# A change to a kernel

A Trainium2 kernel in Tile for eight cores. Each change is traced through the code before it is run; then its result is given, and at the end why.

## The inputs

From the reference program:

~~~python
D_MODEL = 2048
BATCH = 1
SEQ = 128
DEPTH = 1
DEC_BATCH = 1
DEC_SEQ = 256
PAST_LEN = 128
GRID_W = 64
HEAD_SIZE = 64
D_A = 2048
N_HEADS_A = D_A // HEAD_SIZE
D_B = 2048
R_DECAY = 96
R_ICLR = 96
N_DIR = 2
RMS_EPS = 1e-6
GN_EPS = HEAD_SIZE * 1e-5
N_SHIFTED = 3 * D_A + N_DIR * (R_DECAY + R_ICLR)
D_IN = N_SHIFTED + D_A + 4 * D_B + 2 * D_MODEL
kernel_name = "hybrid_rwkv7_shortconv_diffusion_step"
_drawn_inputs = setup_float32
def setup_float32(seed: int = 0) -> dict:
    key = jax.random.key(0)
    ks = jax.random.split(key, 26)
    f32 = jnp.float32
    def nrm(k, shape, s):
        return s * jax.random.normal(k, shape, f32)
    def uni(k, shape, lo, hi):
        return jax.random.uniform(k, shape, f32, lo, hi)
    L, H, N = DEPTH, N_HEADS_A, HEAD_SIZE
    return {
        "x_prompt": nrm(ks[0], (BATCH, SEQ, D_MODEL), 1.0),
        "x_sample": nrm(ks[1], (DEC_BATCH, DEC_SEQ, D_MODEL), 1.0),
        "state_wkv_fwd": nrm(ks[2], (DEC_BATCH, L, H, N, N), 0.5),
        "state_wkv_bwd": nrm(ks[3], (DEC_BATCH, L, H, N, N), 0.5),
        "c": nrm(ks[4], (DEC_BATCH, D_MODEL), 1.0),
        "c_ctx": nrm(ks[5], (D_MODEL,), 1.0),
        "ada_w": nrm(ks[6], (L, D_MODEL, 3 * D_MODEL), 0.5 * D_MODEL ** -0.5),
        "ada_b": nrm(ks[7], (L, 3 * D_MODEL), 0.02),
        "norm_g": 1.0 + nrm(ks[8], (L, D_MODEL), 0.02),
        "w_in": nrm(ks[9], (L, D_MODEL, D_IN), D_MODEL ** -0.5),
        "mu_prev": uni(ks[10], (L, N_SHIFTED), 0.0, 0.5),
        "mu_next": uni(ks[11], (L, N_SHIFTED), 0.0, 0.5),
        "w0": uni(ks[12], (L, N_DIR, D_A), -4.0, -0.5),
        "w2": nrm(ks[13], (L, N_DIR, R_DECAY, D_A), 0.3 * R_DECAY ** -0.5),
        "a0": nrm(ks[14], (L, N_DIR, D_A), 0.1),
        "a2": nrm(ks[15], (L, N_DIR, R_ICLR, D_A), R_ICLR ** -0.5),
        "k_k": 0.85 + nrm(ks[16], (L, D_A), 0.05),
        "k_a": 1.0 + nrm(ks[17], (L, D_A), 0.05),
        "r_k": nrm(ks[18], (L, H, N), 0.1),
        "lnx_g": 1.0 + nrm(ks[19], (L, D_A), 0.02),
        "lnx_b": nrm(ks[20], (L, D_A), 0.01),
        "conv_w": nrm(ks[21], (L, 3, D_B), 3 ** -0.5),
        "w_out_a": nrm(ks[22], (L, D_A, D_MODEL), D_A ** -0.5),
        "w_out_b": nrm(ks[23], (L, D_B, D_MODEL), D_B ** -0.5),
        "w_o": nrm(ks[24], (L, D_MODEL, D_MODEL), D_MODEL ** -0.5),
        "final_g": 1.0 + nrm(ks[25], (D_MODEL,), 0.02),
    }
def setup_float32(seed=0):
    import zlib
    import numpy as np
    out = dict(_drawn_inputs(seed))
    spreads = {}
    factors = {'state_wkv_fwd': 6.576,
     'state_wkv_bwd': 6.235,
     'lnx_g': 8.0,
     'lnx_b': 8.0,
     'final_g': 2.718}
    for name, (base, spread) in spreads.items():
        noise = np.random.default_rng([zlib.crc32(name.encode()), seed]).standard_normal(out[name].shape)
        drawn = base * np.exp(spread * noise) if base else spread * noise
        out[name] = __import__('jax').numpy.asarray(drawn.astype(out[name].dtype))
    for name, factor in factors.items():
        out[name] = (out[name] * factor).astype(out[name].dtype)
    return out
def setup_inputs():
    return {k: jnp.asarray(v).astype(jnp.bfloat16) for k, v in setup_float32(0).items()}
~~~

## The kernel

This version passes the check below. Parts that the changes do not touch are left out, as marked.

~~~python
import math
import ml_dtypes
import numpy as np
import concourse.bass as bass
from concourse import mybir
BF = mybir.dt.bfloat16
F32 = mybir.dt.float32
ALU = mybir.AluOpType
ACT = mybir.ActivationFunctionType
GROUPS = [list(range(8))]
AX = ("core_a", "core_b", "hbm")
D = 2048
DA = 2048
R_LORA = 96
N_SHIFT = 3 * DA + 4 * R_LORA
NP_T = 128
T = 384
TP = 388
HP = 392
GN_EPS = 64e-5
RMS_EPS = 1e-6
def input_shard_spec():
# ... lines 23 to 71 left out
    ident = np.eye(128, dtype=np.float32)
# ... lines 73 to 78 left out
        for hp in range(2):
# ... lines 80 to 87 left out
def kernel(tc, ins, outs):
    nc = tc.nc
    V, A, P, TE, SY = nc.vector, nc.scalar, nc.gpsimd, nc.tensor, nc.sync
    from contextlib import ExitStack
    es = ExitStack()
    with es:
        cst = es.enter_context(tc.sbuf_pool(name="cst", bufs=1))
        wp = es.enter_context(tc.sbuf_pool(name="wp", bufs=4))
        sb = es.enter_context(tc.sbuf_pool(name="sb", bufs=1))
        wk = es.enter_context(tc.sbuf_pool(name="wk", bufs=2))
        pz = es.enter_context(tc.psum_pool(name="pz", bufs=3))
        pw = es.enter_context(tc.psum_pool(name="pw", bufs=4))
        pt = es.enter_context(tc.psum_pool(name="pt", bufs=1))
        w_in = ins["w_in"]
        ada_w = ins["ada_w"]
        last_load = []
        def load_w(src_ap, name):
            t = wp.tile([128, 16, 256], BF, name="w", tag="w")
            last_load.append(SY.dma_start(out=t[:], in_=src_ap.rearrange("(k p) c -> p k c", p=128)))
            return t
        def load_in(col0, name):
            return load_w(w_in[0, :, bass.ds(pid * 256 + col0, 256)], name)
        c_np, m_np, s_np = _constants()
        ib = cst.tile([128, 256], BF, name="ib")
        crow = wk.tile([32, 128], BF, name="crow", tag="c", bufs=3)
        x_nat = sb.tile([128, 3, D], BF, name="x_nat", tag="A")
        SY.dma_start(out=crow[0:16, :], in_=ins["c_ctx"][:].rearrange("(a b) -> a b", b=128))
        A.dma_start(out=crow[16:32, :], in_=ins["c"][0, :].rearrange("(a b) -> a b", b=128))
        SY.dma_start(out=x_nat[:, 0, :], in_=ins["x_prompt"][0])
        SY.dma_start(out=x_nat[:, 1:3, :], in_=ins["x_sample"][0].rearrange("(t p) c -> p t c", p=128))
        pid = SY.partition_id()
        A.dma_start(out=ib[:], in_=nc.inline_tensor(c_np, name="cst_ident")[:])
        ident = ib[:, 0:128]
        bones = ib[:, 128:256]
        prow = wk.tile([128, 128], BF, name="prow", tag="c", bufs=3)
        prow2 = wk.tile([128, 128], BF, name="prow2", tag="c", bufs=3)
        P.memset(prow[:], 0.0)
        P.memset(prow2[:], 0.0)
        r0 = 0
        rows = {}
        def add_rows(dst, keys, ap, n):
            nonlocal r0
            SY.dma_start(out=dst[r0 : r0 + n, 0 : ap.shape[-1]], in_=ap)
            step = n // len(keys)
            for i, key in enumerate(keys):
                rows[key] = r0 + i * step
            r0 += n
        def vec(ap):
            return ap.rearrange("(a b) -> a b", b=128)
        add_rows(prow, ["ng"], vec(ins["norm_g"][0, :]), 16)
        for j in range(3):
            add_rows(prow, [f"adab{j}"], vec(ins["ada_b"][0, bass.ds(pid * 256 + j * D, 256)]), 2)
        early = r0
        aw_sh = load_w(ada_w[0, :, bass.ds(pid * 256, 256)], "aw0")
        aw_sc = load_w(ada_w[0, :, bass.ds(pid * 256 + D, 256)], "aw1")
        w_da = wk.tile([128, 16, 48], BF, name="w_da", tag="f", bufs=4)
        SY.dma_start(
            out=w_da[:],
            in_=w_in[0, :, bass.ds(pid * 48 + 3 * DA, 48)].rearrange("(k p) c -> p k c", p=128),
        )
        for g in range(3):
            add_rows(prow, [f"mup{g}"], vec(ins["mu_prev"][0, bass.ds(pid * 256 + g * DA, 256)]), 2)
            add_rows(prow, [f"mun{g}"], vec(ins["mu_next"][0, bass.ds(pid * 256 + g * DA, 256)]), 2)
        add_rows(prow, ["mupd"], ins["mu_prev"][:, bass.ds(pid * 48 + 3 * DA, 48)], 1)
        add_rows(prow, ["mund"], ins["mu_next"][:, bass.ds(pid * 48 + 3 * DA, 48)], 1)
        late = r0
        wz_k = load_in(DA, "wk")
        wz_r = load_in(0, "wr")
        held = last_load[-2:]
        w2t = cst.tile([48, 2, 2, 256], BF, name="w2t")
        a2t = cst.tile([48, 2, 2, 256], BF, name="a2t")
        for d in range(2):
            held.append(SY.dma_start(out=w2t[:, d], in_=ins["w2"][0, d].rearrange("(h p) c -> p h c", p=48)))
            held.append(SY.dma_start(out=a2t[:, d], in_=ins["a2"][0, d].rearrange("(h p) c -> p h c", p=48)))
        for d in range(2):
            add_rows(prow2, [f"w0{d}"], vec(ins["w0"][0, d, :]), 2)
            add_rows(prow2, [f"a0{d}"], vec(ins["a0"][0, d, :]), 2)
        add_rows(prow2, ["kk"], vec(ins["k_k"][0, :]), 2)
        add_rows(prow2, ["ka"], vec(ins["k_a"][0, :]), 2)
# ... lines 167 to 172 left out
        sel12 = cst.tile([12, 6, 128], BF, name="sel12")
        SY.dma_start(out=sel12[:].rearrange("p a f -> p (a f)"), in_=nc.inline_tensor(s_np, name="cst_sel")[:])
        wz_v = load_in(2 * DA, "wv")
        cm = cst.tile([128, 1216], BF, name="cm")
        SY.dma_start(out=cm[:], in_=nc.inline_tensor(m_np, name="cst_masks")[:])
        s0 = cst.tile([64, 2, 4, 64], BF, name="s0")
        SY.dma_start(out=s0[:, 0], in_=ins["state_wkv_fwd"][0, 0].rearrange("h i j -> i h j"))
        SY.dma_start(out=s0[:, 1], in_=ins["state_wkv_bwd"][0, 0].rearrange("h i j -> i h j"))
        scan_m = cst.tile([128, 390], F32, name="scan_m")
# ... lines 182 to 189 left out
        cols = cst.tile([128, 128], F32, name="cols")
        def transpose_cols(src, n, dst):
            ps = pt.tile([128, n], BF, name="ps_cols", tag="t")
            TE.transpose(ps[:], src, ident[0:n, 0:n])
            V.tensor_copy(dst, ps[:])
        ccol = cst.tile([128, 32], F32, name="ccol")
        transpose_cols(crow[:], 32, ccol[:])
        I32 = mybir.dt.int32
        def rsqrt(dst, x, shape, nm):
            y = wk.tile(shape, F32, name=nm + "_y", tag="rq_y")
            a = wk.tile(shape, F32, name=nm + "_a", tag="rq_a")
            V.tensor_scalar(y[:].bitcast(I32), x.bitcast(I32), -0.5, 1597463007.0, op0=ALU.mult, op1=ALU.add)
            for it in range(2):
                V.scalar_tensor_tensor(a[:], y[:], -0.5, y[:], op0=ALU.mult, op1=ALU.mult)
                V.tensor_tensor(a[:], a[:], x, op=ALU.mult)
                res = V.scalar_tensor_tensor(dst if it == 1 else y[:], a[:], 1.5, y[:], op0=ALU.add, op1=ALU.mult)
            return res
        cols1 = cst.tile([128, 64], F32, name="cols1")
        cols2 = cst.tile([128, 128], F32, name="cols2")
        def col(key, b=0):
            i = rows[key] + b
            return (cols1 if i < late else cols2)[:, i : i + 1]
        cth = cst.tile([128, 32], F32, name="cth")
        A.activation(cth[:], ccol[:], ACT.Tanh, scale=0.5)
        V.tensor_scalar(cth[:], cth[:], 0.5, 0.5, op0=ALU.mult, op1=ALU.add)
        csil = cst.tile([128, 2, 16], BF, name="csil")
        V.tensor_tensor(csil[:].rearrange("p a b -> p (a b)"), cth[:], ccol[:], op=ALU.mult)
        transpose_cols(prow[0:early, :], early, cols[:, 0:early])
        ps_mod = pt.tile([128, 8], F32, name="ps_mod", tag="t")
        def mod_mm(ms):
            for m in ms:
                w = aw_sh if m < 2 else aw_sc
                for k in range(16):
                    TE.matmul(ps_mod[:, 2 * m : 2 * m + 2], w[:, k, 128 * (m % 2) : 128 * (m % 2) + 128], csil[:, :, k], start=k == 0, stop=k == 15)
        def allgather(dst, src, pat):
            with tc.collective(replica_groups=GROUPS, shared_outs=[dst], sems=1) as cc:
                (recv,) = cc.sems
                n = cc.remote_dma_broadcast_einops(dst, src, remote_sem=recv, repeat=pat)
                cc.wait_inc(recv, n, acquire=[dst])
                trig = cc.last_trigger
            return getattr(trig, "ins", trig)
        hT = sb.tile([128, 16, HP], BF, name="hT", tag="H")
# ... lines 232 to 234 left out
        sqk = sb.tile([128, D], BF, name="sqk", tag="yaA")
        sqj = sb.tile([128, D], BF, name="sqj", tag="B")
        ssx = [cst.tile([128, 1 + j], F32, name=f"ssx{j}") for j in range(2)]
        rsx = [cst.tile([128, 1 + j], F32, name=f"rsx{j}") for j in range(2)]
        tok0 = (2, 132, 260)
        def x_rsqrt(j):
            V.tensor_scalar(rsx[j][:], ssx[j][:], 1.0 / D, RMS_EPS, op0=ALU.mult, op1=ALU.add)
            return rsqrt(rsx[j][:], rsx[j][:], [128, 1 + j], f"rx{j}")
        def x_scale(t, j):
            return V.tensor_scalar(x_nat[:, t, :], x_nat[:, t, :], rsx[j][:, t - j : t - j + 1], None, op0=ALU.mult)
# ... lines 245 to 249 left out
        tc.add_manual_dep(
# ... lines 251 to 258 left out
        def x_transpose(t, groups=(0, 1)):
            for g in groups:
                ps = pw.tile([128, 8, 128], BF, name="ps_xt", tag="w")
                for k in range(8):
                    kk = g * 8 + k
                    TE.transpose(ps[:, k, :], x_nat[:, t, kk * 128 : kk * 128 + 128], ident)
                dst = hT[:, g * 8 : g * 8 + 8, tok0[t] : tok0[t] + 128]
                if g % 2:
                    A.copy(dst, ps[:])
                else:
                    V.tensor_copy(dst, ps[:])
        order = ExitStack()
        order.enter_context(tc.manual_schedule(engines={mybir.EngineType.PE}))
# ... lines 272 to 277 left out
        mymod = cst.tile([128, 8], F32, name="mymod")
# ... lines 279 to 285 left out
        modall = cst.tile([128, 8, 8], F32, name="modall")
        mod_sent = allgather(modall[:], mymod[:], "R p f -> S p R f")
        g1 = cst.tile([128, 16, 2], F32, name="g1")
        V.tensor_scalar(g1[:].rearrange("p (r b) s -> p r (b s)", b=2), modall[:, :, 4:8], 1.0, None, op0=ALU.add)
        for late_load in held:
            tc.add_manual_dep(
# ... lines 292 to 307 left out
        def zmm(w, lo, n):
            ps = pz.tile([128, TP], F32, name="ps_z", tag="z")
            for k in range(16):
                TE.matmul(ps[0:n, :], w[:, k, lo : lo + n], hT[:, k, 1:389], start=k == 0, stop=k == 15)
            return ps
        def shifted(ps, n, c0, mp, mn, dst):
            t1 = wk.tile([128, 386], F32, name="sh1", tag="f", bufs=4)
            A.activation(t1[0:n], ps[0:n, 1:387], ACT.Copy, scale=c0)
            t2 = wk.tile([128, 386], F32, name="sh2", tag="f", bufs=4)
            V.scalar_tensor_tensor(t2[0:n], ps[0:n, 0:386], mp, t1[0:n], op0=ALU.mult, op1=ALU.add)
            V.scalar_tensor_tensor(dst[:, 0:128], ps[0:n, 2:130], mn, t2[0:n, 0:128], op0=ALU.mult, op1=ALU.add)
            V.scalar_tensor_tensor(dst[:, 128:384], ps[0:n, 132:388], mn, t2[0:n, 130:386], op0=ALU.mult, op1=ALU.add)
        transpose_cols(prow[0:late, :], late, cols1[:, 0:late])
        mu0 = cst.tile([128, 14], F32, name="mu0")
# ... lines 322 to 324 left out
        V.tensor_tensor(m03, mu_v[:, :, 0, :], mu_v[:, :, 1, :], op=ALU.add)
        V.tensor_tensor(mu0[:, 6:7], col("mupd"), col("mund"), op=ALU.add)
        V.tensor_scalar(mu0[:, 0:7], mu0[:, 0:7], -1.0, 1.0, op0=ALU.mult, op1=ALU.add)
        zda = sb.tile([48, T], BF, name="zda")
        ps = pz.tile([128, TP], F32, name="ps_z", tag="z")
        for k in range(16):
            TE.matmul(ps[0:48, :], w_da[:, k, :], hT[:, k, 1:389], start=k == 0, stop=k == 15)
        shifted(ps, 48, mu0[0:48, 6:7], cols1[0:48, rows["mupd"] : rows["mupd"] + 1], cols1[0:48, rows["mund"] : rows["mund"] + 1], zda[:])
        da_all = sb.tile([48, 8, T], BF, name="da_all", tag="Dd")
        allgather(da_all[:], zda[:], "R p f -> S p R f")
        zs = {"k": [], "r": [], "v": []}
        def z_unit(name, g, w, hp):
            ps = zmm(w, hp * 128, 128)
            t = sb.tile([128, T], BF, name=f"zs_{name}{hp}")
            shifted(ps, 128, mu0[:, 2 * g + hp : 2 * g + hp + 1], col(f"mup{g}", hp), col(f"mun{g}", hp), t[:])
            zs[name].append(t)
# ... lines 341 to 343 left out
        x_own = sb.tile([128, 3, 256], BF, name="x_own")
        xs_own = ins["x_sample"][0, :, bass.ds(pid * 256, 256)]
        SY.dma_start(out=x_own[:, 0, :], in_=ins["x_prompt"][0, :, bass.ds(pid * 256, 256)])
        SY.dma_start(out=x_own[:, 1, :], in_=xs_own[64:192])
        SY.dma_start(out=x_own[0:64, 2, :], in_=xs_own[0:64])
        SY.dma_start(out=x_own[64:128, 2, :], in_=xs_own[192:256])
# ... lines 350 to 359 left out
        def zgen(w, lo, n):
            ps = pz.tile([128, TP], F32, name="ps_z", tag="z")
            for k in range(16):
                TE.matmul(ps[0:n, :], w[:, k, lo : lo + n], hT[:, k, 1:389], start=k == 0, stop=k == 15)
                if k % 4 == 3 and k < 15:
                    yield
            return ps
        upad = []
        for hp in range(2):
            t = sb.tile([128, 396], BF, name=f"upad{hp}")
# ... lines 370 to 372 left out
        def pieces():
            yb = sb.tile([128, 2, T], BF, name="yb")
            for hp in range(2):
                lo = hp * 128
                px = yield from zgen(w_x, lo, 128)
                xb = wk.tile([128, TP], BF, name="xb", tag="c", bufs=3)
# ... lines 379 to 388 left out
                u1 = wk.tile([128, 392], F32, name="u1", tag="cu", bufs=1)
                A.activation(u1[:], upad[hp][:, 1:393], ACT.Copy, scale=col("cw1", hp))
                V.scalar_tensor_tensor(u1[:], upad[hp][:, 0:392], col("cw0", hp), u1[:], op0=ALU.mult, op1=ALU.add)
                u2 = wk.tile([128, 394], BF, name="u2", tag="c", bufs=3)
# ... lines 393 to 395 left out
                ub = wk.tile([128, T], BF, name="ub", tag="c", bufs=3)
# ... lines 397 to 405 left out
                tg = wk.tile([128, TP], BF, name="tg", tag="c", bufs=3)
                A.activation(tg[:], pg[:], ACT.Tanh, scale=0.5)
                sg = wk.tile([128, TP], BF, name="sg", tag="c", bufs=3)
# ... lines 409 to 412 left out
            yb_all = sb.tile([128, 8, 2 * T], BF, name="yb_all", tag="A")
            allgather(yb_all[:], yb[:].rearrange("p a b -> p (a b)"), "R p f -> S p R f")
            for hp in range(2):
                pg = yield from zgen(w_ga, hp * 128, 128)
                tg = wk.tile([128, TP], BF, name="tg", tag="c", bufs=3)
                A.activation(tg[:], pg[:], ACT.Tanh, scale=0.5)
                t = sb.tile([128, T], BF, name=f"sga{hp}")
# ... lines 420 to 423 left out
            for lst, w, nm in ((tmb, w_mb, "tmb"), (tma, w_ma, "tma")):
                for m in range(2):
                    pg = yield from zgen(w, m * 128, 128)
                    t = sb.tile([128, T], BF, name=f"{nm}{m}")
# ... lines 428 to 431 left out
            for m in range(2):
                ps = pz.tile([128, T], F32, name="ps_yb", tag="z")
# ... lines 434 to 437 left out
                t = sb.tile([128, T], BF, name=f"ybm{m}")
# ... lines 439 to 441 left out
        work = pieces()
        def fill(n):
            for _ in range(n):
                next(work, None)
        transpose_cols(prow2[0:r0, :], r0, cols2[:, 0:r0])
        z_unit("r", 0, wz_r, 0)
        hw0 = cst.tile([128, 8], F32, name="hw0")
        V.tensor_scalar(hw0[:], cols2[:, rows["w00"] : rows["w00"] + 8], 0.5, None, op0=ALU.mult)
        hka = cst.tile([128, 4], F32, name="hka")
        V.tensor_scalar(hka[:, 0:2], cols2[:, rows["ka"] : rows["ka"] + 2], 0.5, None, op0=ALU.mult)
        V.tensor_scalar(hka[:, 2:4], cols2[:, rows["ka"] : rows["ka"] + 2], -0.5, 1.0, op0=ALU.mult, op1=ALU.add)
        S_LW = -0.5 * math.exp(-0.5)
        AR, KT, BT, DC, KD = {}, {}, {}, {}, {}
        DCt = cst.tile([128, 2, 2, 6], F32, name="DCt")
        def low_rank(d, hp):
            hs = slice(hp * 128, hp * 128 + 128)
            ps = pw.tile([128, T], F32, name="ps_wl", tag="w")
            for h in range(2):
                TE.matmul(ps[:], w2t[:, d, h, hs], twd[:, 2 * d + h, :], start=h == 0, stop=h == 1)
            thw = wk.tile([128, T], BF, name="thw", tag="s", bufs=8)
            A.activation(thw[:], ps[:], ACT.Tanh, bias=hw0[:, 4 * d + hp : 4 * d + hp + 1], scale=0.5)
            ps = pw.tile([128, T], F32, name="ps_al", tag="w")
            for h in range(2):
                TE.matmul(ps[:], a2t[:, d, h, hs], da_all[:, 4 + 2 * d + h, :], start=h == 0, stop=h == 1)
            tha = wk.tile([128, T], BF, name="tha", tag="s", bufs=8)
            A.activation(tha[:], ps[:], ACT.Tanh, bias=hw0[:, 4 * d + 2 + hp : 4 * d + 3 + hp], scale=0.5)
            return thw, tha
        def prep(d, hp, thw, tha):
            lw = wk.tile([128, 6, 65], F32, name="lw", tag="f", bufs=4)
            P.memset(lw[:, :, 0:1], 0.0)
            P.tensor_scalar(lw[:, :, 1:65], thw[:].rearrange("p (c t) -> p c t", c=6), S_LW, S_LW, op0=ALU.mult, op1=ALU.add)
            pc = wk.tile([128, 6, 65], F32, name="pc", tag="f", bufs=4)
# ... lines 474 to 476 left out
            def ex(src, sign, nm):
                t = wk.tile([128, T], BF, name=nm, tag="s", bufs=8)
                A.activation(t[:].rearrange("p (c t) -> p c t", c=6), src, ACT.Exp, scale=sign)
                return t
# ... lines 481 to 484 left out
            gk = wk.tile([128, T], BF, name="gk", tag="s", bufs=8)
            P.tensor_scalar(gk[:], tha[:], hka[:, hp : hp + 1], hka[:, 2 + hp : 3 + hp], op0=ALU.mult, op1=ALU.add)
            kd = sb.tile([128, T], BF, name=f"kd{d}{hp}")
            V.tensor_tensor(kd[:], zs["k"][hp][:], gk[:], op=ALU.mult)
            KD[d, hp] = kd
            an = wk.tile([128, T], BF, name="an", tag="s", bufs=8)
            P.tensor_scalar(an[:], tha[:], -0.5, -0.5, op0=ALU.mult, op1=ALU.add)
            kka = wk.tile([128, T], BF, name="kka", tag="s", bufs=8)
            V.tensor_tensor(kka[:], nkk[hp][:], an[:], op=ALU.mult)
            ar = sb.tile([128, 2, T], BF, name=f"ar{d}{hp}")
            V.tensor_tensor(ar[:, 0, :], nkk[hp][:], ea[:], op=ALU.mult)
            V.tensor_tensor(ar[:, 1, :], zs["r"][hp][:], er[:], op=ALU.mult)
            kt = sb.tile([128, T], BF, name=f"kt{d}{hp}")
            V.tensor_tensor(kt[:], kd[:], ek[:], op=ALU.mult)
            bt = sb.tile([128, T], BF, name=f"bt{d}{hp}")
# ... lines 500 to 502 left out
        ps12 = pt.tile([128, 3, 2, 2], F32, name="ps_ss", tag="t")
        for hp in range(2):
            kx = sb.tile([128, T], BF, name=f"nkk{hp}")
            V.tensor_scalar(kx[:], zs["k"][hp][:], col("kk", hp), None, op0=ALU.mult)
            ksq = wk.tile([128, T], BF, name="ksq", tag="s", bufs=8)
# ... lines 508 to 511 left out
        x12 = cst.tile([128, 12], F32, name="x12")
        V.tensor_scalar(x12[:], ps12[:].rearrange("p a b c -> p (a b c)"), 1e-24, None, op0=ALU.max)
        y12 = cst.tile([128, 12], BF, name="y12")
        rsqrt(y12[:], x12[:], [128, 12], "rk")
        twd = sb.tile([48, 4, T], BF, name="twd", tag="mgA")
        A.activation(twd[:], da_all[:, 0:4, :], ACT.Tanh)
# ... lines 518 to 521 left out
        psr = pt.tile([12, 128], BF, name="ps_rt", tag="t")
        TE.transpose(psr[:], y12[:], ident)
        rnT = cst.tile([12, 128], BF, name="rnT")
        V.tensor_copy(rnT[:], psr[:])
        for hp in range(2):
            ps = pw.tile([128, T], F32, name="ps_rn", tag="w")
# ... lines 528 to 538 left out
        ps = pt.tile([128, 2, 2], F32, name="ps_gt", tag="t")
# ... lines 540 to 542 left out
        gcol = cst.tile([128, 6], BF, name="gcol")
        gadd = cst.tile([128, 2, 2], F32, name="gadd")
# ... lines 545 to 550 left out
        grow = cst.tile([128, 3, 256], BF, name="grow")
        for j in range(3):
            pr = pt.tile([128, 256], F32, name="ps_gr", tag="t")
            for m in range(2):
                i = 4 + m if j == 2 else 2 * m + j
                TE.matmul(pr[:, 128 * m : 128 * m + 128], gcol[:, i : i + 1].to_broadcast([128, 128]), ident, start=True, stop=True)
            A.copy(grow[:, j, :], pr[:])
            fill(2)
        vn = sb.tile([128, 3, 2, 128], BF, name="vn")
        ps = pw.tile([128, 6, 128], BF, name="ps_vn", tag="w")
# ... lines 561 to 566 left out
        for blk in range(3):
            ps = pw.tile([128, 8, 128], BF, name="ps_kb", tag="w")
# ... lines 569 to 573 left out
            t = sb.tile([128, 2, 2, 2, 128], BF, name=f"kbn{blk}")
            A.copy(t[:].rearrange("p a b c f -> p (a b c) f"), ps[:])
            kbn.append(t)
        def chunk_of(g, sig, e):
            d = (sig + e) % 2
            base, n = ((0, 2), (2, 4), (2, 4))[g]
            step = sig + (2 if g == 2 else 0)
            return d, base + (step if d == 0 else n - 1 - step)
        units = [(sig, q, hp, e) for sig in range(2) for q in range(2) for hp in range(2) for e in range(2)]
        def uslot(sig, q, hp):
            return sig * 4 + q * 2 + hp
        KS, BS, X2 = [], [], []
        inv_t = sb.tile([128, 12, 8, 64], BF, name="inv_t", tag="I")
        for g in range(3):
            ks = sb.tile([128, 8, 128], BF, name=f"ks{g}")
            bs = sb.tile([128, 8, 128], BF, name=f"bs{g}")
            x2 = inv_t[:, 4 * g + 1]
            for kind in range(3):
                wdt = 64 if kind == 2 else 128
                pss = [pw.tile([128, 2, 2, wdt], F32, name="ps_sc", tag="w") for q in range(2)]
# ... lines 594 to 607 left out
                for q in range(2):
# ... lines 609 to 611 left out
                    if kind < 2:
                        src = wk.tile([128, 2, 2, 128], BF, name="raw", tag="f", bufs=4)
# ... lines 614 to 621 left out
                fill(2 if kind == 1 else 1)
            KS.append(ks)
            BS.append(bs)
            X2.append(x2)
        def new_state(nm):
            t = wk.tile([128, 2, 128], BF, name=nm, tag=nm, bufs=1 if nm[2] == "0" else 2)
            P.memset(t[:], 0.0)
            return t
        zero_st = sb.tile([128, 2, 128], BF, name="zero_st")
        P.memset(zero_st[:], 0.0)
        sfin = sb.tile([128, 2, 2, 64], BF, name="sfin")
        sinit = {}
        pss = pt.tile([128, 4, 64], BF, name="ps_s0", tag="t")
        for d in range(2):
            for hp in range(2):
                TE.transpose(pss[:, 2 * d + hp, :], s0[:, d, 2 * hp : 2 * hp + 2, :].rearrange("i h j -> i (h j)"), ident[0:64, 0:64])
        for d in range(2):
            st = new_state(f"st1{d}")
            for q in range(2):
                qs = slice(64 * q, 64 * q + 64)
                dst = st[qs, :, qs]
                if d == 0:
                    V.tensor_copy(dst, pss[qs, 0:2, :])
                else:
                    V.tensor_tensor(dst, pss[qs, 2:4, :], DCt[qs, 1, :, 5:6].to_broadcast([64, 2, 64]), op=ALU.mult)
            sinit[d] = st
        def lev_mask(g, b, dst):
            (V if b == 1 or (b == 2 and g < 2) else P).tensor_tensor(
                dst.rearrange("p (s u) f -> p s u f", s=2),
                BS[g][:, :, 0:64].rearrange("p (s u) f -> p s u f", s=2),
                m_lev[b].unsqueeze(2).to_broadcast([128, 2, 4, 64]),
                op=ALU.mult,
            )
        def mm16(ps, lhs, rhs):
            for u in range(8):
                for e in range(2):
                    es_ = slice(64 * e, 64 * e + 64)
                    TE.matmul(ps[es_, u, :], lhs[es_, u, :], rhs[es_, u, :], start=True, stop=True)
        eyeb = eye64.unsqueeze(1).to_broadcast([128, 8, 64])
        X, Z = [None] * 3, [None] * 3
# ... lines 662 to 668 left out
        for b in (2, 4, 8, 16, 32):
            Y = [None] * 3
            for g in range(3):
                nb = wk.tile([128, 8, 64], BF, name="nb", tag="nb", bufs=3)
                lev_mask(g, b, nb[:])
                ps = pw.tile([128, 8, 64], F32, name="ps_y", tag="w")
                mm16(ps, nb, X[g])
                Y[g] = wk.tile([128, 8, 64], BF, name="yl", tag="yl", bufs=3)
                A.copy(Y[g][:], ps[:])
            fill(1)
            for g in range(3):
                psz = pw.tile([128, 8, 64], F32, name="ps_zl", tag="w")
                mm16(psz, Y[g], Z[g])
                if b < 32:
                    psx = pw.tile([128, 8, 64], F32, name="ps_xl", tag="w")
# ... lines 684 to 689 left out
                else:
                    Zn = sb.tile([128, 8, 64], BF, name=f"zt{g}")[:]
# ... lines 692 to 694 left out
        ZT = Z
        bon = []
        for hp in range(2):
            kds = wk.tile([128, T], BF, name="kds", tag="s", bufs=8)
            P.tensor_tensor(kds[:], KD[0, hp][:], KD[1, hp][:], op=ALU.add)
            rr = wk.tile([128, T], BF, name="rr", tag="s", bufs=8)
            P.tensor_scalar(rr[:], zs["r"][hp][:], col("rk", hp), None, op0=ALU.mult)
            pb = wk.tile([128, T], BF, name="pb", tag="s", bufs=8)
            P.tensor_tensor(pb[:], rr[:], kds[:], op=ALU.mult)
            ps = pw.tile([128, T], F32, name="ps_bo", tag="w")
            TE.matmul(ps[:], bones, pb[:], start=True, stop=True)
            t = sb.tile([128, T], BF, name=f"bon{hp}")
            V.tensor_tensor(t[:], ps[:], zs["v"][hp][:], op=ALU.mult)
            bon.append(t)
        def accumulate(*groups):
            n = len(groups[0])
            for i in range(n):
                for mms in groups:
                    o, l, r = mms[i]
                    TE.matmul(o, l, r, start=i == 0, stop=i == n - 1, skip_group_check=True)
        yacc = []
# ... lines 716 to 719 left out
        def step(g, i):
# ... lines 721 to 725 left out
            psx = pw.tile([128, 2, 2, 64], F32, name="ps_x", tag="w")
# ... lines 727 to 742 left out
            xx = wk.tile([128, 2, 2, 64], BF, name="xx", bufs=3)
            V.tensor_copy(xx[:], psx[:])
            yield
            psa = pw.tile([128, 2, 2, 64], F32, name="ps_sa", tag="w")
# ... lines 747 to 752 left out
            sa = wk.tile([128, 2, 2, 64], BF, name="sa", bufs=3)
            A.copy(sa[:], psa[:])
            yield
            if not last or g == 0:
                both, psts = [], []
                for e in range(2):
                    d, c = info[e]
                    es_ = slice(64 * e, 64 * e + 64)
                    pst = pw.tile([128, 2, 128], F32, name="ps_st", tag="w")
# ... lines 762 to 771 left out
                for e in range(2):
# ... lines 773 to 782 left out
                    else:
                        cn = c if d == 0 else c - 1
                        st = wk.tile([128, 2, 128], BF, name=f"st{g}{d}", tag=f"st{g}{d}", bufs=2 if g else 1)
# ... lines 786 to 792 left out
            psy = pw.tile([128, 2, 2, 64], F32, name="ps_yy", tag="w")
# ... lines 794 to 812 left out
            if i < half:
                ys = sb.tile([128, 2, 2, 64], F32, name=f"ys{g}{i}")
                A.copy(ys[:], psy[:])
                ysave.append(ys)
            else:
                ys = ysave[len(steps) - 1 - i]
                V.tensor_tensor(ys[:], psy[:], ys[:], op=ALU.add)
                yacc.append((ys, [c for _, c in info]))
        def flat(ap):
            return ap.rearrange("p r a b -> p r (a b)")
        SEG = ((0, 1), (3, 4), (2, 5))
        ya = [sb.tile([128, 2, 2, 64], BF, name=f"ya{i}") for i in range(3)]
        def seg_view(ap, seg):
            if seg == 2:
                return ap.rearrange("p (a b) -> p a b", b=192)[:, :, 128:192]
            lo = (0, 192)[seg]
            return ap[:, lo : lo + 128].rearrange("p (a b) -> p a b", b=64)
        def group_norm(ys, chunks):
            yv = ys[:].rearrange("p a b i -> p (a b) i")
            mu = wk.tile([128, 4], F32, name="mu")
            V.tensor_reduce(mu[:], yv, axis=mybir.AxisListType.X, op=ALU.add)
            V.tensor_scalar(mu[:], mu[:], 1.0 / 64, None, op0=ALU.mult)
            yc = wk.tile([128, 4, 64], F32, name="yc", tag="f", bufs=4)
            V.tensor_tensor(yc[:], yv, mu[:].unsqueeze(2).to_broadcast([128, 4, 64]), op=ALU.subtract)
            sq = wk.tile([128, 4, 64], F32, name="ysq", tag="f", bufs=4)
            A.activation(sq[:], yc[:], ACT.Square)
            var = wk.tile([128, 4], F32, name="var")
            V.tensor_reduce(var[:], sq[:], axis=mybir.AxisListType.X, op=ALU.add)
            V.tensor_scalar(var[:], var[:], 1.0 / 64, GN_EPS, op0=ALU.mult, op1=ALU.add)
            rsqrt(var[:], var[:], [128, 4], "rv")
            yn = wk.tile([128, 4, 64], BF, name="yn")
            V.tensor_tensor(yn[:], yc[:], var[:].unsqueeze(2).to_broadcast([128, 4, 64]), op=ALU.mult)
            return yn
        def gate_seg(yn, chunks):
            seg = SEG.index(tuple(sorted(chunks)))
            psn = pt.tile([128, 2, 128], BF, name="ps_yn", tag="t")
            for hp in range(2):
                TE.transpose(psn[:, hp, :], yn[:, 2 * hp : 2 * hp + 2, :].rearrange("p a i -> p (a i)"), ident)
            for hp in range(2):
                yl = wk.tile([128, 2, 64], BF, name="yl_")
                for e in range(2):
                    pos = SEG[seg].index(chunks[e])
                    A.activation(yl[:, pos, :], psn[:, hp, 64 * e : 64 * e + 64], ACT.Identity, bias=col("lb", hp), scale=col("lg", hp))
                V.tensor_tensor(yl[:], yl[:], seg_view(bon[hp][:], seg), op=ALU.add)
                V.scalar_tensor_tensor(ya[seg][:, hp], yl[:], 0.5, seg_view(sga[hp][:], seg), op0=ALU.mult, op1=ALU.mult)
            send(flat(ya_all[seg]), ya[seg][:].rearrange("p h a b -> p (h a b)"), more=seg == 0)
        W = 256 + 2
        U16 = mybir.dt.uint16
        ya_all = [sb.tile([128, 8, 2, 128], BF, name=f"ya_all{i}", tag=("yaA", "B", "C")[i])[:] for i in range(3)]
        mg_t = sb.tile([128, 2, 8, 2, 128], BF, name="mg_t", tag="Dd")
        mg_all = [sb.tile([128, 8, 2, 128], BF, name="mg_all0", tag="mgA")[:], mg_t[:, 0], mg_t[:, 1]]
        fin_all = sb.tile([128, 3, 8, W], BF, name="fin_all", tag="I")
        sf_all = sb.tile([128, 8, 256], BF, name="sf_all")
        exchange = []
        def send(dst, src, more=None):
            cc = exchange[1]
            sem = cc.sems[exchange[0]]
            n = cc.remote_dma_broadcast_einops(dst, src, remote_sem=sem, repeat="R p f -> S p R f")
            exchange.append((dst, n))
            if more:
                return
            cc.wait_inc(sem, sum(n for _, n in exchange[2:]), acquire=[d for d, _ in exchange[2:]])
            del exchange[2:]
            exchange[0] += 1
        def merge(seg):
            mg = sb.tile([128, 2, 2, 64], BF, name=f"mg{seg}")
            for m in range(2):
                ps = pz.tile([128, 2, 64], F32, name="ps_ya", tag="z")
                for k in range(16):
                    TE.matmul(ps[:].rearrange("p a b -> p (a b)"), w_oa[:, k, m * 128 : m * 128 + 128], ya_all[seg][:, k // 2, k % 2, :], start=k == 0, stop=k == 15)
                tt = wk.tile([128, 2, 64], F32, name="mgt", tag="f", bufs=4)
                V.scalar_tensor_tensor(tt[:], seg_view(tma[m][:], seg), 1.0, ps[:], op0=ALU.add, op1=ALU.mult)
                V.tensor_tensor(mg[:, m], tt[:], seg_view(ybm[m][:], seg), op=ALU.add)
            send(mg_all[seg].rearrange("p r a b -> p r (a b)"), mg[:].rearrange("p h a b -> p (h a b)"))
        def project(seg):
            fin = sb.tile([128, W], BF, name=f"fin{seg}")
            ps = pz.tile([128, 256], F32, name="ps_o", tag="z")
            for k in range(16):
                TE.matmul(ps[:], mg_all[seg][:, k // 2, k % 2, :], w_oo[:, k, :], start=k == 0, stop=k == 15)
            xr = wk.tile([128, 256], F32, name="xr", tag="f", bufs=4)
            V.tensor_tensor(xr[:], ps[:], grow[:, min(seg, 1), :], op=ALU.mult)
            V.tensor_tensor(xr[:], xr[:], x_own[:, seg, :], op=ALU.add)
            sqo = wk.tile([128, 256], BF, name="sqo", tag="s", bufs=8)
            A.activation(sqo[:], xr[:], ACT.Square, accum_out=fin[:, 256:258].bitcast(F32))
            V.tensor_tensor(fin[:, 0:256], xr[:], grow[:, 2, :], op=ALU.mult)
            send(fin_all[:, seg].bitcast(U16), fin[:].bitcast(U16), more=seg == 1)
        def finish(segs):
            n = len(segs)
            ss = slice(segs[0], segs[-1] + 1)
            tot = wk.tile([128, n], F32, name=f"tot{n}")
            part = fin_all[:, ss, :, 256:258].bitcast(F32).rearrange("p s r a -> p s (r a)")
            V.tensor_reduce(tot[:], part, axis=mybir.AxisListType.X, op=ALU.add)
            V.tensor_scalar(tot[:], tot[:], 1.0 / D, RMS_EPS, op0=ALU.mult, op1=ALU.add)
            rsqrt(tot[:], tot[:], [128, n], f"rt{n}")
            for seg in segs:
                of = fin_all[:, seg, :, 0:256]
                V.tensor_scalar(of, of, tot[:, seg - segs[0] : seg - segs[0] + 1], None, op0=ALU.mult)
                if seg < 2:
                    dst = outs[0][0] if seg == 0 else outs[1][0, 64:192, :]
                    SY.dma_start(out=dst.rearrange("p (r c) -> p r c", r=8), in_=of)
                else:
                    SY.dma_start(out=outs[1][0, 0:64, :].rearrange("p (r c) -> p r c", r=8), in_=of[0:64])
                    A.dma_start(out=outs[1][0, 192:256, :].rearrange("p (r c) -> p r c", r=8), in_=of[64:128])
        def states_out():
            psf = pt.tile([128, 2, 128], BF, name="ps_sf", tag="t")
            for d in range(2):
                for hp in range(2):
                    TE.transpose(psf[64 * d : 64 * d + 64, hp, :], sfin[:, d, hp, :], ident)
            sfo = sb.tile([128, 256], BF, name="sfo")
            A.copy(sfo[:], psf[:].rearrange("p a b -> p (a b)"))
            send(sf_all[:], sfo[:])
            for d in range(2):
                SY.dma_start(
                    out=outs[2 + d][0, 0].rearrange("h i j -> i h j"),
                    in_=sf_all[64 * d : 64 * d + 64].rearrange("p r (u j) -> p (r u) j", j=64),
                )
        def run(*gens, n=0):
            live = list(gens)
            while live:
                live = [g for g in live if next(g, 0) is None]
                fill(n)
        outs_a = [sf_all[:]] + [flat(t) for t in ya_all] + [flat(t) for t in mg_all]
        outs_a += [fin_all[:, i].bitcast(U16) for i in range(3)]
        with tc.collective(replica_groups=GROUPS, shared_outs=outs_a, sems=8) as cc:
# ... lines 937 to 950 left out
            next(s13)
            yn1 = group_norm(*yacc[1])
            fill(1)
            next(s13)
            gate_seg(yn0, yacc[0][1])
            next(s13)
            next(s13, None)
            states_out()
            yn2 = group_norm(*yacc[2])
            fill(1)
            gate_seg(yn1, yacc[1][1])
            fill(6)
            gate_seg(yn2, yacc[2][1])
            fill(100)
            for seg in range(3):
                merge(seg)
            for seg in range(3):
                project(seg)
        finish((0,))
        finish((1, 2))
        order.close()
~~~

## The check

Each version is built for the chip and then run in the instruction-level simulator with its race detector on. The run must end, and the outputs must be finite and agree with the reference within bounds. A version can fail by a data race, a semaphore race, a deadlock, NaN or inf, wrong values, a read of memory that it has not written, or a refusal by the build. The simulator fills memory that was never written with NaN and refuses most reads of bytes that still belong to an earlier tile. Tile gives a tile its slot at its first write; tiles of one tag take their slots in the order in which the code first writes them, while other ready work may be reordered; a deadlock over slots is found when the kernel is built. The race detector takes semaphore waits and drains, with what follows from them, as order. Queue order serves between TensorE's matmuls and transposes, except in the row-tile case below; on another engine it does not order a compute instruction's write after an earlier compute instruction's read, whatever the distance. It also counts as data races, when nothing orders them, two engines on one PSUM bank and 32-partition quadrant, reads included; two matmuls from different row tiles of one tiling mode into one bank and quadrant; and two Pool instructions in which different Q7 cores both read or both write the same 16 partitions, the cores being counted from each operand's start partition. A wait on an engine's compute instruction covers its earlier compute instructions. Most reads of SBUF or PSUM bytes last written under another tensor's name are refused, padding included.

## Change 1, to the kernel above

~~~diff
--- before.py
+++ after.py
@@ -127,7 +127,7 @@
         rows = {}
         def add_rows(dst, keys, ap, n):
             nonlocal r0
-            SY.dma_start(out=dst[r0 : r0 + n, 0 : ap.shape[-1]], in_=ap)
+            (P if dst is prow2 else SY).dma_start(out=dst[r0 : r0 + n, 0 : ap.shape[-1]], in_=ap)
             step = n // len(keys)
             for i, key in enumerate(keys):
                 rows[key] = r0 + i * step
@@ -140,25 +140,33 @@
         early = r0
         aw_sh = load_w(ada_w[0, :, bass.ds(pid * 256, 256)], "aw0")
         aw_sc = load_w(ada_w[0, :, bass.ds(pid * 256 + D, 256)], "aw1")
-        w_da = wk.tile([128, 16, 48], BF, name="w_da", tag="f", bufs=4)
+        w_da = sb.tile([128, 16, 112], BF, name="w_da", tag="C")
+        P.memset(w_da[:, :, 48:64], 0.0)
         SY.dma_start(
-            out=w_da[:],
+            out=w_da[:, :, 0:48],
             in_=w_in[0, :, bass.ds(pid * 48 + 3 * DA, 48)].rearrange("(k p) c -> p k c", p=128),
         )
+        P.tensor_copy(w_da[:, :, 64:112], w_da[:, :, 0:48])
+        wz_k = wp.tile([128, 16, 256], BF, name="w", tag="w")
+        wk_src = w_in[0, :, bass.ds(pid * 256 + DA, 256)].rearrange("(k p) c -> p k c", p=128)
+        SY.dma_start(out=wz_k[:, 0:8], in_=wk_src[:, 0:8])
+        held = [SY.dma_start(out=wz_k[:, 8:16], in_=wk_src[:, 8:16])]
         for g in range(3):
             add_rows(prow, [f"mup{g}"], vec(ins["mu_prev"][0, bass.ds(pid * 256 + g * DA, 256)]), 2)
             add_rows(prow, [f"mun{g}"], vec(ins["mu_next"][0, bass.ds(pid * 256 + g * DA, 256)]), 2)
+        SY.dma_start(out=prow[r0 : r0 + 1, 64:112], in_=ins["mu_prev"][:, bass.ds(pid * 48 + 3 * DA, 48)])
         add_rows(prow, ["mupd"], ins["mu_prev"][:, bass.ds(pid * 48 + 3 * DA, 48)], 1)
+        SY.dma_start(out=prow[r0 : r0 + 1, 64:112], in_=ins["mu_next"][:, bass.ds(pid * 48 + 3 * DA, 48)])
         add_rows(prow, ["mund"], ins["mu_next"][:, bass.ds(pid * 48 + 3 * DA, 48)], 1)
         late = r0
-        wz_k = load_in(DA, "wk")
         wz_r = load_in(0, "wr")
-        held = last_load[-2:]
-        w2t = cst.tile([48, 2, 2, 256], BF, name="w2t")
-        a2t = cst.tile([48, 2, 2, 256], BF, name="a2t")
-        for d in range(2):
-            held.append(SY.dma_start(out=w2t[:, d], in_=ins["w2"][0, d].rearrange("(h p) c -> p h c", p=48)))
-            held.append(SY.dma_start(out=a2t[:, d], in_=ins["a2"][0, d].rearrange("(h p) c -> p h c", p=48)))
+        held.append(last_load[-1])
+        w2t = cst.tile([112, 2, 256], BF, name="w2t")
+        a2t = cst.tile([112, 2, 256], BF, name="a2t")
+        for t, nm in ((w2t, "w2"), (a2t, "a2")):
+            P.memset(t[:], 0.0)
+            for h in range(2):
+                held.append(SY.dma_start(out=t[64 * h : 64 * h + 48], in_=ins[nm][0, :, 48 * h : 48 * h + 48, :].rearrange("d p c -> p d c")))
         for d in range(2):
             add_rows(prow2, [f"w0{d}"], vec(ins["w0"][0, d, :]), 2)
             add_rows(prow2, [f"a0{d}"], vec(ins["a0"][0, d, :]), 2)
@@ -325,13 +333,15 @@
         V.tensor_tensor(m03, mu_v[:, :, 0, :], mu_v[:, :, 1, :], op=ALU.add)
         V.tensor_tensor(mu0[:, 6:7], col("mupd"), col("mund"), op=ALU.add)
         V.tensor_scalar(mu0[:, 0:7], mu0[:, 0:7], -1.0, 1.0, op0=ALU.mult, op1=ALU.add)
-        zda = sb.tile([48, T], BF, name="zda")
-        ps = pz.tile([128, TP], F32, name="ps_z", tag="z")
-        for k in range(16):
-            TE.matmul(ps[0:48, :], w_da[:, k, :], hT[:, k, 1:389], start=k == 0, stop=k == 15)
-        shifted(ps, 48, mu0[0:48, 6:7], cols1[0:48, rows["mupd"] : rows["mupd"] + 1], cols1[0:48, rows["mund"] : rows["mund"] + 1], zda[:])
-        da_all = sb.tile([48, 8, T], BF, name="da_all", tag="Dd")
-        allgather(da_all[:], zda[:], "R p f -> S p R f")
+        zda = sb.tile([112, T], BF, name="zda")
+        ps = zmm(w_da, 0, 112)
+        shifted(ps, 112, mu0[0:112, 6:7], cols1[0:112, rows["mupd"] : rows["mupd"] + 1], cols1[0:112, rows["mund"] : rows["mund"] + 1], zda[:])
+        da_all = sb.tile([112, 9, T], BF, name="da_all", tag="Dd")
+        da_lo, da_hi = da_all[0:64, 1:9, :], da_all[64:112, 0:8, :]
+        with tc.collective(replica_groups=GROUPS, shared_outs=[da_lo, da_hi], sems=2) as cc:
+            for sem, dst, src in zip(cc.sems, (da_lo, da_hi), (zda[0:64, :], zda[64:112, :])):
+                n = cc.remote_dma_broadcast_einops(dst, src, remote_sem=sem, repeat="R p f -> S p R f")
+                cc.wait_inc(sem, n, acquire=[dst])
         zs = {"k": [], "r": [], "v": []}
         def z_unit(name, g, w, hp):
             ps = zmm(w, hp * 128, 128)
@@ -456,13 +466,11 @@
         def low_rank(d, hp):
             hs = slice(hp * 128, hp * 128 + 128)
             ps = pw.tile([128, T], F32, name="ps_wl", tag="w")
-            for h in range(2):
-                TE.matmul(ps[:], w2t[:, d, h, hs], twd[:, 2 * d + h, :], start=h == 0, stop=h == 1)
+            TE.matmul(ps[:], w2t[:, d, hs], twd[:, d, :], start=True, stop=True)
             thw = wk.tile([128, T], BF, name="thw", tag="s", bufs=8)
             A.activation(thw[:], ps[:], ACT.Tanh, bias=hw0[:, 4 * d + hp : 4 * d + hp + 1], scale=0.5)
             ps = pw.tile([128, T], F32, name="ps_al", tag="w")
-            for h in range(2):
-                TE.matmul(ps[:], a2t[:, d, h, hs], da_all[:, 4 + 2 * d + h, :], start=h == 0, stop=h == 1)
+            TE.matmul(ps[:], a2t[:, d, hs], da_all[:, 5 + 2 * d, :], start=True, stop=True)
             tha = wk.tile([128, T], BF, name="tha", tag="s", bufs=8)
             A.activation(tha[:], ps[:], ACT.Tanh, bias=hw0[:, 4 * d + 2 + hp : 4 * d + 3 + hp], scale=0.5)
             return thw, tha
@@ -513,8 +521,8 @@
         V.tensor_scalar(x12[:], ps12[:].rearrange("p a b c -> p (a b c)"), 1e-24, None, op0=ALU.max)
         y12 = cst.tile([128, 12], BF, name="y12")
         rsqrt(y12[:], x12[:], [128, 12], "rk")
-        twd = sb.tile([48, 4, T], BF, name="twd", tag="mgA")
-        A.activation(twd[:], da_all[:, 0:4, :], ACT.Tanh)
+        twd = sb.tile([112, 2, T], BF, name="twd", tag="mgA")
+        A.activation(twd[:], da_all[:, 1:5:2, :], ACT.Tanh)
         z_unit("r", 0, wz_r, 1)
         lr = [None] * 4
         lr[0] = low_rank(0, 0)
@@ -556,6 +564,28 @@
                 TE.matmul(pr[:, 128 * m : 128 * m + 128], gcol[:, i : i + 1].to_broadcast([128, 128]), ident, start=True, stop=True)
             A.copy(grow[:, j, :], pr[:])
             fill(2)
+        def new_state(nm):
+            t = wk.tile([128, 2, 128], BF, name=nm, tag=nm, bufs=1 if nm[2] == "0" else 2)
+            P.memset(t[:], 0.0)
+            return t
+        zero_st = sb.tile([128, 2, 128], BF, name="zero_st")
+        P.memset(zero_st[:], 0.0)
+        sfin = sb.tile([128, 2, 2, 64], BF, name="sfin")
+        sinit = {}
+        pss = pt.tile([128, 4, 64], BF, name="ps_s0", tag="t")
+        for d in range(2):
+            for hp in range(2):
+                TE.transpose(pss[:, 2 * d + hp, :], s0[:, d, 2 * hp : 2 * hp + 2, :].rearrange("i h j -> i (h j)"), ident[0:64, 0:64])
+        for d in range(2):
+            st = new_state(f"st1{d}")
+            for q in range(2):
+                qs = slice(64 * q, 64 * q + 64)
+                dst = st[qs, :, qs]
+                if d == 0:
+                    V.tensor_copy(dst, pss[qs, 0:2, :])
+                else:
+                    V.tensor_tensor(dst, pss[qs, 2:4, :], DCt[qs, 1, :, 5:6].to_broadcast([64, 2, 64]), op=ALU.mult)
+            sinit[d] = st
         vn = sb.tile([128, 3, 2, 128], BF, name="vn")
         ps = pw.tile([128, 6, 128], BF, name="ps_vn", tag="w")
         for blk in range(3):
@@ -623,28 +653,6 @@
             KS.append(ks)
             BS.append(bs)
             X2.append(x2)
-        def new_state(nm):
-            t = wk.tile([128, 2, 128], BF, name=nm, tag=nm, bufs=1 if nm[2] == "0" else 2)
-            P.memset(t[:], 0.0)
-            return t
-        zero_st = sb.tile([128, 2, 128], BF, name="zero_st")
-        P.memset(zero_st[:], 0.0)
-        sfin = sb.tile([128, 2, 2, 64], BF, name="sfin")
-        sinit = {}
-        pss = pt.tile([128, 4, 64], BF, name="ps_s0", tag="t")
-        for d in range(2):
-            for hp in range(2):
-                TE.transpose(pss[:, 2 * d + hp, :], s0[:, d, 2 * hp : 2 * hp + 2, :].rearrange("i h j -> i (h j)"), ident[0:64, 0:64])
-        for d in range(2):
-            st = new_state(f"st1{d}")
-            for q in range(2):
-                qs = slice(64 * q, 64 * q + 64)
-                dst = st[qs, :, qs]
-                if d == 0:
-                    V.tensor_copy(dst, pss[qs, 0:2, :])
-                else:
-                    V.tensor_tensor(dst, pss[qs, 2:4, :], DCt[qs, 1, :, 5:6].to_broadcast([64, 2, 64]), op=ALU.mult)
-            sinit[d] = st
         def lev_mask(g, b, dst):
             (V if b == 1 or (b == 2 and g < 2) else P).tensor_tensor(
                 dst.rearrange("p (s u) f -> p s u f", s=2),
@@ -895,18 +903,21 @@
             sqo = wk.tile([128, 256], BF, name="sqo", tag="s", bufs=8)
             A.activation(sqo[:], xr[:], ACT.Square, accum_out=fin[:, 256:258].bitcast(F32))
             V.tensor_tensor(fin[:, 0:256], xr[:], grow[:, 2, :], op=ALU.mult)
-            send(fin_all[:, seg].bitcast(U16), fin[:].bitcast(U16), more=seg == 1)
+            send(fin_all[:, seg].bitcast(U16), fin[:].bitcast(U16))
         def finish(segs):
             n = len(segs)
             ss = slice(segs[0], segs[-1] + 1)
-            tot = wk.tile([128, n], F32, name=f"tot{n}")
+            tot = wk.tile([128, n], F32, name=f"tot{segs[0]}")
             part = fin_all[:, ss, :, 256:258].bitcast(F32).rearrange("p s r a -> p s (r a)")
             V.tensor_reduce(tot[:], part, axis=mybir.AxisListType.X, op=ALU.add)
             V.tensor_scalar(tot[:], tot[:], 1.0 / D, RMS_EPS, op0=ALU.mult, op1=ALU.add)
-            rsqrt(tot[:], tot[:], [128, n], f"rt{n}")
+            rsqrt(tot[:], tot[:], [128, n], f"rt{segs[0]}")
             for seg in segs:
                 of = fin_all[:, seg, :, 0:256]
-                V.tensor_scalar(of, of, tot[:, seg - segs[0] : seg - segs[0] + 1], None, op0=ALU.mult)
+                if seg == 0:
+                    A.activation(of, of, ACT.Copy, scale=tot[:])
+                else:
+                    V.tensor_scalar(of, of, tot[:], None, op0=ALU.mult)
                 if seg < 2:
                     dst = outs[0][0] if seg == 0 else outs[1][0, 64:192, :]
                     SY.dma_start(out=dst.rearrange("p (r c) -> p r c", r=8), in_=of)
@@ -920,7 +931,7 @@
                     TE.transpose(psf[64 * d : 64 * d + 64, hp, :], sfin[:, d, hp, :], ident)
             sfo = sb.tile([128, 256], BF, name="sfo")
             A.copy(sfo[:], psf[:].rearrange("p a b -> p (a b)"))
-            send(sf_all[:], sfo[:])
+            send(sf_all[:], sfo[:], more=True)
             for d in range(2):
                 SY.dma_start(
                     out=outs[2 + d][0, 0].rearrange("h i j -> i h j"),
@@ -952,14 +963,16 @@
             yn1 = group_norm(*yacc[1])
             fill(1)
             next(s13)
-            gate_seg(yn0, yacc[0][1])
+            fill(1)
             next(s13)
             next(s13, None)
+            yn2 = group_norm(*yacc[2])
+            gate_seg(yn0, yacc[0][1])
+            fill(1)
             states_out()
-            yn2 = group_norm(*yacc[2])
-            fill(1)
+            fill(2)
             gate_seg(yn1, yacc[1][1])
-            fill(6)
+            fill(4)
             gate_seg(yn2, yacc[2][1])
             fill(100)
             for seg in range(3):
@@ -967,5 +980,6 @@
             for seg in range(3):
                 project(seg)
         finish((0,))
-        finish((1, 2))
+        finish((1,))
+        finish((2,))
         order.close()
~~~

### Trace

1. The diff in order.
 - `add_rows`: rows of `prow2` are loaded from `P`'s queue.
 - `w_da`: moves from `wk` tag "f" to `sb` tag "C", shape [128,16,112]; `wz_k` loads in two halves; `prow` gains columns 64:112 for two rows; `w2t`/`a2t` become [112,2,256].
 - `zda`/`da_all`: 112 partitions, `da_all` [112,9,T] on tag "Dd", a collective with two semaphores.
 - `low_rank`, `twd`: one matmul with K = 112 instead of two with K = 48.
 - `new_state`, `zero_st`, `sfin`, `ps_s0`: moved ahead of `vn`.
 - `project`/`finish`: each final segment has its own semaphore; segment 0 is scaled on ScalarE.
 - `states_out`: `send(sf_all[:], sfo[:], more=True)`.
 - Tail: `yn2` before `gate_seg(yn0)`, fills moved, three `finish` calls.

2. `add_rows`. `dst is prow2` selects Pool for w0, a0, kk and ka; these sources use no `pid`. There is no cast, so either issuing engine is legal. Lines 167 to 172 are left out; further rows there cannot be checked.

3. `w_da`. Who writes all 112 columns? `P.memset(w_da[:, :, 48:64], 0.0)`, the load of 0:48, and `P.tensor_copy(w_da[:, :, 64:112], w_da[:, :, 0:48])`, which Tile orders after the load. Bytes: 16·112·2 = 3584 per partition, below the 8·2·128·2 = 4096 of `ya_all2` on the same tag. Tag "w" first receives aw_sh, aw_sc, wz_k, wz_r: four tiles in four slots.

4. `prow` rows. The added DMA writes `prow[r0 : r0 + 1, 64:112]` before `add_rows` raises `r0`, so both halves of "mupd" are in one row, and likewise "mund". Columns 48:64 hold the memset's zeros. After `transpose_cols(prow[0:late, :], ...)`, partitions 64:112 of those columns repeat partitions 0:48. `mu0[:, 6:7]` is computed over all partitions, so `mu0[0:112, 6:7]` is written.

5. `zda`. `zmm(w_da, 0, 112)` takes `w[:, k, 0:112]`. Rows 0:48 and 64:112 are equal; rows 48:64 are zero times `hT`, hence zero. `shifted` writes token columns 0:128 and 128:384 on 112 partitions. The dropped `ps[0:48]` read has no leftover.

6. `da_all` slots. `da_lo = da_all[0:64, 1:9]` puts core r in slot r+1; `da_hi = da_all[64:112, 0:8]` puts core r in slot r. Slot 1 thus holds core 0 low, core 1 high; slot 3 cores 2 and 3; slot 5 cores 4 and 5; slot 7 cores 6 and 7. `twd` reads `1:5:2`, slots 1 and 3; `low_rank` reads `5 + 2 * d`, slots 5 and 7. The old pairs 2d, 2d+1 and 4+2d, 5+2d are reproduced. Is an unwritten half-slot read? Slot 0 low and slot 8 high are never indexed. Size 9·384·2 = 6912 is below the 8192 of `mg_t` on "Dd".

7. Do the two waits in that collective lock? Every core sends low, waits on semaphore 0, sends high, waits on semaphore 1. Low sends precede every wait on low, so all proceed. Each semaphore has one destination and one wait.

8. `w2t`. `ins[nm][0, :, 48h:48h+48, :]` rearranged "d p c -> p d c" gives [48,2,256], into partitions 64h to 64h+48. Rows 48:64 are zero from the memset, against finite zeros in `da_all` and `twd`. One `start=True, stop=True` matmul sums both halves with operands starting at partition 0. The values agree.

9. Moved state block. `DCt` is written in `prep`, whose lines and calls are partly left out, so its completion before the new place is unseen. `st10` and `st11` have two slots each. `ps_s0` sits on `pt` tag "t" after the last `ps_gr` was copied by `A.copy`. Nothing printed breaks.

10. `yn2` before `gate_seg(yn0)`. `yn` has `wk`'s two slots: `yn0`, `yn1` occupy them, and `yn2`'s first write needs `yn0` released. Does that wait close a cycle? `yn0` is released by two PE transposes. PE is in code order; those transposes follow the matmuls of `s13`, none of which reads `yn2`. Vector work may be reordered around the blocked write. `yc` for `yn2` holds one of four "f" slots, and `gate_seg` takes none from "f". From the printed lines there is no cycle, only a delay.

11. Semaphore count in the big collective (lines 937 to 950, which set up `exchange`, are left out). g = 0 gives chunks (0,1), segment 0. If `yacc[0]` is segment 0, `gate_seg(yn0)` sends with `more=True` and returns. `states_out` now also returns early. `gate_seg(yn1)` then runs `wait_inc(sem, ...)` for three destinations on semaphore 0. `ya2` uses 1, the `mg` sends 2, 3, 4, the `fin` sends 5, 6, 7: eight, as `sems=8` provides.

12. Who waits before `sf_all` is read? Formerly `send(sf_all[:], sfo[:])` ended in `cc.wait_inc(..., acquire=[...])` with `sf_all` among the acquired. Now `if more: return` leaves before it. The very next lines are `SY.dma_start(out=outs[2 + d][0, 0]..., in_=sf_all[64 * d : 64 * d + 64]...)`, for d = 0 and 1. The acquire naming `sf_all` is executed only in the send inside `gate_seg(yn1, ...)`, after `fill(2)`.

13. Can something else order those DMAs after the arrivals? The eight blocks of `sf_all` come from eight cores; a local instruction that starts the broadcast says nothing of peers' data. The receiving semaphore is the sole evidence, and no wait on it lies ahead of the two reads. Tile records dependencies in the order traced: the later acquire can only be made to follow the reads. The Trainium skill's DMA page states that nothing orders DMAs across the 16 engines and that a DMA reading what another wrote must wait for its full completion semaphore. Sharing the SY queue would not help either. So the reads of `sf_all` and the remote writes into it are unordered on every schedule.

14. How does that show? The reads may run before any block has landed, when `sf_all` is unwritten in its own untagged slot; or blocks land during them. Either way the pair of accesses has no order, which the race detector reports unless an unwritten read stops the run first. Whether the builder itself objects to touching a shared output before its acquire, the Trainium skill does not say.

15. `finish`. `A.activation(of, of, ACT.Copy, scale=tot[:])` has a [128,1] scale, SBUF to SBUF. For (1,) and (2,), `tot` is [128,1] and `tot[:]` is the right column. `part` covers 8 partial sums per segment, already acquired in `project`. This holds.

16. Weighing. The layout change to 112 partitions is consistent, and the `yn` slot pressure resolves. The lost wait before the `sf_all` reads is certain from printed lines. A data race between the state-output DMAs and the remote writes is forecast; an unwritten read is the alternative sign of the same fault, and a builder refusal is less likely.

Verdict before the run: it fails with a data race (chance of passing: 5 in 100).

### Result

The version failed with a data race.

~~~text
concourse.bass_interp.WorkerRaceCondition: Worker process crashed during simulation: 1 (exit code 1), 2 (exit code 1), 3 (exit code 1), 4 (exit code 1), 5 (exit code 1), 7 (exit code 1), 8 (exit code 1)
Worker 1 raised bass_rust.RaceCondition: Multi-core race on sf_all_2220: prior op issued by core 0, current op issued by core 0 (detected on core 0)
READ(sf_all_2220) without proper synchronization with prior op WRITE(sf_all_2220) that updates collective_4_88 to 4, but this READ only waited on collective_4_88 >= 0. The current op is SDMA packets on HWDGE queue of SP (qSPDynamicHW) engines 0,1,2,3,4,5,6,7,8,9,10,11,12,13,14,15 (#47 on engine 0).
Prior Instruction I-2752 :  PL RemoteDMABroadcastHostgenTriggerAnt wait:S[Activation_88]>=114 out=[dt.bfloat16@sf_all_2220_set:[[2048, 128], [1, 2048]]] in=[dt.bfloat16@sfo_2750_set:[[256, 128], [1, 256]]] contiguous_bytes=512 remote_sem=105 remote_sem_name=collective_4_88 local_sem_update=SyncUpdate(sync_type='semaphore', id=130, ant_name='DMAHOSTGEN1_88', update_mode='sem-add-imm', update_value=16, update_reg=None) src_stride_d=0 src_stride_i=262144 src_stride_j=0 dst_stride_s=512 dst_stride_i=262144 dst_stride_j=0 dim_i=128 dim_j=1 dst_shared=False cce=0 cce_dtype=0 replica_group_size=8 por [cut]
Current Instruction I-2753 :  SP DMACopy wait:S[DMAHOSTGEN1_88]>=48 out=[dt.bfloat16@out_2_set:[[64, 64], [4096, 32], [1, 64]]] in=[dt.bfloat16@sf_all_2220_set:[[2048, 64], [64, 32], [1, 64]]] queue=qSPDynamicHW mode=Copy oob_is_err=True cce_op=AluOpType.bypass single_packet=False ant_dge_precooked=False  update:S[DMAHW1_88]+=16 layer=timed_kernel
Prior Instruction Traceback:
File "kernel.py", line 972, in kernel
states_out()
File "kernel.py", line 934, in states_out
send(sf_all[:], sfo[:], more=True)
File "kernel.py", line 878, in send
n = cc.remote_dma_broadcast_einops(dst, src, remote_sem=sem, repeat="R p f -> S p R f")
~~~

## Trying a fix

Steps 12 and 13 found this fault. Instruction I-2753 reads sf_all with collective_4_88 >= 0, while the broadcast I-2752 raises that semaphore to 4. Its only other wait, DMAHOSTGEN1_88 >= 48, is local. The patch puts the reads behind the acquire declared by gate_seg(yn1, ...), since all eight semaphores of this call are in use.

~~~diff
--- before.py
+++ after.py
@@ -933,4 +933,5 @@
             A.copy(sfo[:], psf[:].rearrange("p a b -> p (a b)"))
             send(sf_all[:], sfo[:], more=True)
+        def states_store():
             for d in range(2):
                 SY.dma_start(
@@ -973,4 +974,5 @@
             fill(2)
             gate_seg(yn1, yacc[1][1])
+            states_store()
             fill(4)
             gate_seg(yn2, yacc[2][1])
~~~

The send in gate_seg(yn1, ...) declares the summed count of three broadcasts and acquires sf_all, so both state stores now wait for every arrival. Semaphore use stays at eight and no tile is added. The other sends are all acquired before their readers are traced. What remains open is anything after the old stop: the per-segment final sends, the ScalarE scaling, and the values of the 112-partition layout. They look sound, so a pass is likely. Chance of passing: 84 in 100.

The patched version passed the check.

The run confirms that the state stores are ordered once traced behind the acquire; the patched version was not run on a chip. The patch cures the fault and keeps the shared semaphore. It gives up storing the states before the segment 1 broadcast is traced: they now wait for its arrivals too. Calling `states_store()` at any later printed place inside the collective would serve as well.

## Why change 1 failed

The rule comes from the code and a settled fact of the tools: reads of a buffer wait for arrivals if a `cc.wait_inc` naming it in `acquire=` was traced earlier, and here nothing else made them wait. Before the change, `more` was left at None in the states' send, so that the declaration was traced ahead of the stores.

On a chip the fault would do harm as well: no printed wait holds the stores for peers' data, and the DMA page requires the completion semaphore before dependent bytes are read. No chip run was made.

The trace in hindsight. The forecast was right. Steps 12 and 13 decided it.

Step 7 is false in "Every core sends low, waits on semaphore 0, sends high": `cc.wait_inc` executes nothing there and holds no later send; it makes later reads of `da_lo` wait. Its conclusion of no lock stands. The word "executed" in step 12 is likewise to be read as declared. Step 11 is wrong that `states_out` returns early: only `send` does, and `states_out` goes on to its stores, as step 12 says.

The printed message reports the race, and the builder did not refuse the early read. Steps 2, 9 and 11 rested partly on left-out lines. The patched version keeps the 112-partition layout, the moved state block and the early `yn2`, so the doubts in steps 4 to 10 are settled for the simulator. The trace named no second fault, and the run of the patched version showed none.

To carry over. When a broadcast's `wait_inc` is merged into a later send, check that every read of the received buffer is traced after the call whose `acquire=` names it. A wait on the sender's local semaphore does not cover peers' arrivals.
